# A change to a kernel

A Trainium2 kernel in raw Bass. Each change is traced through the code before it is run; then its result is given, and at the end why.

## The inputs

From the reference program:

~~~python
D_MODEL = 2048
BATCH = 1
SEQ = 512
DEPTH = 1
D_HEAD = 64
N_ATTN_HEADS = D_MODEL // 256
D_VALUE = 2 * D_HEAD
ATTN_WIDTH = N_ATTN_HEADS * D_VALUE
CONV_WIDTH = D_MODEL // 2
CONV_SIZE = 3
Q_BLOCK = 128
ROPE_THETA = 10000.0
NORM_EPS = 1e-5
DEEPNORM_ALPHA = (2.0 * DEPTH) ** 0.25
DEEPNORM_BETA = (8.0 * DEPTH) ** -0.25
SEG_WIDTHS = (ATTN_WIDTH, ATTN_WIDTH, ATTN_WIDTH, ATTN_WIDTH,
              CONV_WIDTH, CONV_WIDTH, CONV_WIDTH, CONV_WIDTH,
              D_MODEL, D_MODEL)
IN_WIDTH = sum(SEG_WIDTHS)
SEG_SPLITS = tuple(int(v) for v in np.cumsum(SEG_WIDTHS)[:-1])
kernel_name = "hybrid_diffattn_shortconv_gated_deepnorm"
_drawn_inputs = setup_inputs
def setup_inputs(seed: int = 0) -> dict:
    key = jax.random.key(seed)
    ks = jax.random.split(key, 20)
    f32 = jnp.float32
    L, D = DEPTH, D_MODEL
    nrm = lambda k, shape: jax.random.normal(k, shape, f32)
    x = nrm(ks[0], (BATCH, SEQ, D))
    c = nrm(ks[1], (BATCH, D))
    positions = jnp.broadcast_to(jnp.arange(SEQ, dtype=jnp.int32), (BATCH, SEQ))
    w_mod = nrm(ks[2], (L, D, 3 * D)) * (0.2 * D ** -0.5)
    b_mod = nrm(ks[3], (L, 3 * D)) * 0.02
    col_scale = jnp.concatenate([
        jnp.full((w,), DEEPNORM_BETA if i in (2, 6) else 1.0, f32)
        for i, w in enumerate(SEG_WIDTHS)])
    w_in = nrm(ks[4], (L, D, IN_WIDTH)) * (D ** -0.5) * col_scale
    lq1 = nrm(ks[5], (L, D_HEAD)) * 0.1
    lk1 = nrm(ks[6], (L, D_HEAD)) * 0.1
    lq2 = nrm(ks[7], (L, D_HEAD)) * 0.1
    lk2 = nrm(ks[8], (L, D_HEAD)) * 0.1
    subln_gain = 1.0 + 0.02 * nrm(ks[9], (L, D_VALUE))
    conv_w = nrm(ks[10], (L, CONV_SIZE, CONV_WIDTH)) * (CONV_SIZE ** -0.5)
    w_proj_a = nrm(ks[11], (L, ATTN_WIDTH, D)) * (DEEPNORM_BETA * ATTN_WIDTH ** -0.5)
    w_proj_b = nrm(ks[12], (L, CONV_WIDTH, D)) * (DEEPNORM_BETA * CONV_WIDTH ** -0.5)
    w_out = nrm(ks[13], (L, D, D)) * (DEEPNORM_BETA * D ** -0.5)
    ln_gain = 1.0 + 0.02 * nrm(ks[14], (L, D))
    ln_bias = 0.02 * nrm(ks[15], (L, D))
    return {"x": x, "c": c, "positions": positions, "w_mod": w_mod, "b_mod": b_mod,
            "w_in": w_in, "lambda_q1": lq1, "lambda_k1": lk1, "lambda_q2": lq2,
            "lambda_k2": lk2, "subln_gain": subln_gain, "conv_w": conv_w,
            "w_proj_a": w_proj_a, "w_proj_b": w_proj_b, "w_out": w_out,
            "ln_gain": ln_gain, "ln_bias": ln_bias}
def setup_inputs(seed=0):
    import zlib
    import numpy as np
    out = dict(_drawn_inputs(seed))
    spreads = {}
    factors = {'b_mod': 8.0,
     'lambda_q1': 200.0,
     'lambda_k1': 8.0,
     'lambda_q2': 8.0,
     'lambda_k2': 8.0,
     'subln_gain': 111.29,
     'conv_w': 4.026,
     'w_proj_a': 3.367,
     'w_proj_b': 4.109,
     'ln_gain': 21.425,
     'ln_bias': 21.331}
    for name, (base, spread) in spreads.items():
        noise = np.random.default_rng([zlib.crc32(name.encode()), seed]).standard_normal(out[name].shape)
        drawn = base * np.exp(spread * noise) if base else spread * noise
        out[name] = __import__('jax').numpy.asarray(drawn.astype(out[name].dtype))
    for name, factor in factors.items():
        out[name] = (out[name] * factor).astype(out[name].dtype)
    return out
~~~

## The kernel

This version passes the check below. Parts that the changes do not touch are left out, as marked.

~~~python
from contextlib import ExitStack
import numpy as np
import concourse.bass as bass
from concourse import mybir
F32 = mybir.dt.float32
F32R = mybir.dt.float32r
I32 = mybir.dt.int32
ALU = mybir.AluOpType
ACT = mybir.ActivationFunctionType
AX = mybir.AxisListType
P = 128
D = 2048
T = 512
KT = D // P
HEADS = 8
DH = 64
SEG = 1024
NT = T // P
COLS = 512
GATE_A, GATE_B = 8 * SEG, 8 * SEG + D
EPS = 1e-5
ALPHA = 2.0 ** 0.25
LAMBDA_INIT = 0.8 - 0.6
BIG = 3.0e38
RAW_START = 4
BASE = 1
GROUPS = 8
G_COLS = 2 * P
MOD_CHUNKS = 4
MOD_STEPS = 4
SCALE_SLOTS = 8
SHIFT_SLOTS = 4
SHIFTS = D // COLS
SCALE_STEPS = GROUPS * MOD_CHUNKS * MOD_STEPS
V_COLS = (896, 896, 1024, 1600)
V_FIRST = tuple(c * 5 // 8 for c in V_COLS)
LEAD = 3
SLOTS = 4
HC_HALVES, HC_BLOCKS = 16, 2
MERGE_HALVES, MERGE_BLOCKS = 12, 2
OUT_HALVES, OUT_BLOCKS = 8, 1
MERGES = D // COLS
G2 = GROUPS * 2 + 2
Q0 = G2 + 8
HEAD0 = Q0 + 8
FIRST_BLOCKS = 2
G_TILES = 3
SPILLED = 12
ENDS = SPILLED // 4
A0, A_BLOCK0 = HEAD0 + HEADS * HC_HALVES - HC_HALVES // 2, FIRST_BLOCKS + HEADS * HC_BLOCKS
A_END0 = A0 + MERGE_HALVES
A_END_BLOCK = A_BLOCK0 + MERGE_BLOCKS
B0, B_BLOCK0 = A_END0 + 4 * ENDS, A_END_BLOCK + ENDS
BIAS_PIECES = 6
SHIFT_BEFORE = (G2 + 2, G2 + 5, Q0 + 1, Q0 + 5)
O0, O_BLOCK0 = B0 + MERGES * MERGE_HALVES, B_BLOCK0 + MERGES * MERGE_BLOCKS
HALVES = O0 + (D // COLS) * OUT_HALVES
PHASE_TILES = ((3, 2), (1, 0))
SCORE_AT = {(0, 3): (0, 0), (0, 2): (1, 0), (1, 3): (2, 0), (1, 2): (3, 0),
            (0, 1): (0, 0), (0, 0): (0, 256), (1, 1): (1, 0), (1, 0): (1, 256)}
TURNED_AT = {3: (0, 0), 2: (1, 0), 0: (1, 384), 1: (2, 0)}
PROB_AT = {3: 0, 2: 512, 0: 896, 1: 1024}
PACKED = 1280
C_IDENT, C_MASK, C_FREQ, C_SIGN, C_WIDTH = 0, 128, 256, 257, 258
def constants():
    c = np.zeros((P, C_WIDTH), np.float32)
    c[:, C_IDENT:C_IDENT + P] = np.eye(P)
    q, k = np.meshgrid(np.arange(P), np.arange(P), indexing="ij")
    c[:, C_MASK:C_MASK + P] = np.where(k <= q, BIG, -BIG)
    freq = (10000.0 ** (-np.arange(0, DH, 2) / DH)).astype(np.float32)
    c[:, C_FREQ] = np.tile(freq, 4)
    c[:, C_SIGN] = np.where((np.arange(P) // 32) % 2 == 0, -1.0, 1.0)
    return c
def decoder_block(nc, x, xT, cT, positions, w_mod, b_mod, b_cols, w_in, lams, gain, conv_w, w_tail,
                  ln_gain, ln_bias, consts, out):
    ctx = ExitStack()
    with ctx:
        def sb(name, shape, dt=F32, scope=None):
            return (scope or ctx).enter_context(nc.sbuf_tensor(name, shape, dt))
        def sem(name):
            return ctx.enter_context(nc.semaphore(name))
# ... lines 82 to 86 left out
        gain_col, eps_col, one_col = cols3[:, 0:1], cols3[:, 1:2], cols3[:, 2:3]
# ... lines 88 to 99 left out
        raw = sb("raw", [P, 2, 4, COLS])
# ... lines 101 to 106 left out
        sin = sb("sin", [P, T])
        def stage(name_shapes):
            scope = ExitStack()
            made = [sb(n, s, d, scope) for n, s, d in name_shapes]
            scope.close()
            return made
        with ExitStack() as place:
            mod_sum = sb("mod_sum", [P, 2, 2, COLS], F32, place)
# ... lines 115 to 121 left out
        x_in, w_mod_in, lam_in = stage([("x_in", [P, KT, T], F32),
                                        ("w_mod_in", [P, SHIFT_SLOTS * MOD_STEPS * COLS], F32),
                                        ("lam_in", [P, 4, DH], F32)])
# ... lines 125 to 141 left out
        acc = ctx.enter_context(nc.psum_tensor("acc", [P, 4, COLS], F32))
        sc = ctx.enter_context(nc.psum_tensor("sc", [P, 3, 512], F32))
        misc = ctx.enter_context(nc.psum_tensor("misc", [P, 512], F32))
        g_raw = nc.dram_tensor("g_raw", (SPILLED * P, T), F32, kind="Internal").ap().rearrange(
            "(n p) t -> p n t", p=P)
        def scale_in(c):
            at = (c % SCALE_SLOTS) * MOD_STEPS * G_COLS
            return w_mod_in[:, at:at + MOD_STEPS * G_COLS].rearrange("p (k c) -> p k c", k=MOD_STEPS)
        def shift_in(d):
            at = (d % SHIFT_SLOTS) * MOD_STEPS * COLS
            return w_mod_in[:, at:at + MOD_STEPS * COLS].rearrange("p (k c) -> p k c", k=MOD_STEPS)
        def scores(m, t, first, last):
            b, c0 = SCORE_AT[m, t]
            return misc[:, c0 + first:c0 + last] if b == 3 else sc[:, b, c0 + first:c0 + last]
        ident = cst[:, C_IDENT:C_IDENT + P]
        mask = cst[:, C_MASK:C_MASK + P]
        b_in = sem("b_in")
        small_in = sem("small_in")
        ones_set = sem("ones_set")
        c_in = sem("c_in")
        x_landed = [sem("x_landed0"), sem("x_landed1")]
        bias_in = sem("bias_in")
        sums_clear = sem("sums_clear")
        scale_landed = [sem(f"scale_landed{s}") for s in range(SCALE_SLOTS)]
        shift_landed = [sem(f"shift_landed{s}") for s in range(SHIFT_SLOTS)]
        mod_step = sem("mod_step")
        shift_ready = sem("shift_ready")
        u2_full = sem("u2_full")
# ... lines 170 to 185 left out
        raw_landed = [sem("raw_landed0"), sem("raw_landed1")]
# ... lines 187 to 226 left out
        SMALL = 5
        block = ctx.enter_context(nc.Block())
        @block.gpsimd
        def _(pool):
            def store(n, first, tiles, source):
                pool.dma_start(g_raw[:, first:first + tiles, :], source).then_inc(g_stored[n], 16)
            for n in range(4):
                pool.wait_ge(bank_drained[n], 1 + BASE)
# ... lines 235 to 242 left out
            def gate_piece(i, m):
                pool.wait_ge(gate_free, i * 4 + (m + 1))
                pool.dma_start(gate_in[:, :],
                               w_mod[bass.ds(i * (2 * P) + (m // 2) * P, P),
                                     2 * D + (m % 2) * (D // 2):2 * D + (m % 2 + 1) * (D // 2)]
                               ).then_inc(gate_landed, 16)
            def bias_piece(i, j):
                pool.wait_ge(bias_free, i * BIAS_PIECES + (j + 3))
                pool.dma_start(bias_w[:, :],
                               w_in[bass.ds(i * (2 * P) + (j // 3) * P, P),
                                    GATE_A + (j % 3) * COLS:GATE_A + (j % 3 + 1) * COLS]
                               ).then_inc(bias_landed, 16)
# ... lines 255 to 273 left out
        def _(sp):
            sp.dma_start(c_col[:, :], cT).then_inc(c_in, 16)
            sp.dma_start(b_col[:, :], b_cols).then_inc(b_in, 16)
            def wait_raw(i, per, u):
                sp.wait_ge(lo_ready, i * (2 * per) + (2 * (u - 1) + RAW_START))
            def head_unit(s, col, raw_slot):
                rows = w_in[s * 4 * P:(s + 1) * 4 * P, 0:4 * SEG]
                quarter(rows, col, raw_slot)
            def conv_unit(s, col, raw_slot):
                rows = w_in[s * 4 * P:(s + 1) * 4 * P, 4 * SEG:8 * SEG]
                quarter(rows, col, raw_slot)
            def quarter(rows, col, raw_slot, tiles=4):
                view = rows.rearrange("(k p) (g c) -> p k g c", p=P, g=4)
                for k in range(tiles):
                    sp.dma_start(raw[:, raw_slot, k, :].rearrange("p (g c) -> p g c", g=4),
                                 view[:, k, :, bass.ds(col, P)]).then_inc(raw_landed[raw_slot], 16)
            def scale_chunk(c):
                g, n = divmod(c, MOD_CHUNKS)
                if c >= SCALE_SLOTS:
                    sp.wait_ge(mod_step, MOD_STEPS * (c - SCALE_SLOTS + 1))
                rows = w_mod[n * MOD_STEPS * P:(n + 1) * MOD_STEPS * P, D + g * G_COLS:D + (g + 1) * G_COLS]
                sp.dma_start(scale_in(c), rows.rearrange("(k p) c -> p k c", p=P)
                             ).then_inc(scale_landed[c % SCALE_SLOTS], 16)
            def shift_chunk(d):
                j, n = divmod(d, MOD_CHUNKS)
                if d < SHIFT_SLOTS:
                    sp.wait_ge(mod_step, SCALE_STEPS - MOD_STEPS * (SCALE_SLOTS - 2 * d - 2))
                else:
                    sp.wait_ge(mod_step, SCALE_STEPS + MOD_STEPS * (d - SHIFT_SLOTS + 1))
                rows = w_mod[n * MOD_STEPS * P:(n + 1) * MOD_STEPS * P, j * COLS:(j + 1) * COLS]
                sp.dma_start(shift_in(d), rows.rearrange("(k p) c -> p k c", p=P)
                             ).then_inc(shift_landed[d % SHIFT_SLOTS], 16)
            def plain_unit(w, r, col, i, per, unit):
                wait_raw(i, per, unit)
                sp.dma_start(raw[:, unit % 2], w[r * 4 * P:(r + 1) * 4 * P, bass.ds(col, COLS)].rearrange(
                    "(k p) c -> p k c", p=P)).then_inc(raw_landed[unit % 2], 64)
            for g in range(GROUPS):
                for n in range(MOD_CHUNKS):
                    scale_chunk(g * MOD_CHUNKS + n)
                    if n == 1:
                        sp.dma_start(x_in[:, 2 * g:2 * g + 2, :],
                                     xT[g * 2 * P:(g + 1) * 2 * P, :].rearrange("(k p) t -> p k t", p=P)
                                     ).then_inc(x_landed[g % 2], 16)
                    if n == 2:
                        if g >= 2:
                            wait_raw(0, 0, g)
                        rows = w_in[g * 2 * P:(g + 1) * 2 * P, GATE_A:GATE_A + (4 + G_TILES) * P].rearrange(
                            "(k p) c -> p k c", p=P)
                        sp.dma_start(raw[:, g % 2, 0:2, :], rows[:, :, 0:COLS]).then_inc(raw_landed[g % 2], 32)
                        sp.dma_start(raw[:, g % 2, 2:4, 0:G_TILES * P], rows[:, :, COLS:COLS + G_TILES * P]
                                     ).then_inc(raw_landed[g % 2], 32)
            wait_raw(0, 0, GROUPS)
            sp.dma_start(raw[:, 0, :, :].rearrange("p a (b c) -> p (a b) c", c=P),
                         w_in[:, GATE_A + (4 + G_TILES) * P:GATE_A + (5 + G_TILES) * P].rearrange(
                             "(k p) c -> p k c", p=P)).then_inc(raw_landed[0], 64)
            shift_chunk(0)
            shift_chunk(1)
            def gate_unit(r):
                plain_unit(w_in, r, GATE_A + 2 * COLS, 0, 0, G2 // 2 + r)
            def first_unit(r):
                wait_raw(0, 0, Q0 // 2 + r)
                head_unit(r, 0, (Q0 // 2 + r) % 2)
            gate_unit(0)
            shift_chunk(2)
            shift_chunk(3)
            sp.dma_start(cst[:, :], consts).then_inc(small_in, 16)
            sp.dma_start(sin[:, :].bitcast(I32), positions.broadcast_to([P, T])).then_inc(small_in, 16)
            sp.dma_start(conv_col[:, :], conv_w).then_inc(small_in, 16)
            sp.dma_start(gain_col[:, :], gain).then_inc(small_in, 16)
            sp.dma_start(lam_in[:, :, :].rearrange("p a d -> p (a d)"),
                         lams.broadcast_to([P, 4 * DH])).then_inc(small_in, 16)
            gate_unit(1)
            shift_chunk(4)
            gate_unit(2)
            for d in (5, 6, 7):
                shift_chunk(d)
            gate_unit(3)
            for d in (8, 9, 10):
                shift_chunk(d)
            first_unit(0)
            shift_chunk(11)
            shift_chunk(12)
            first_unit(1)
            shift_chunk(13)
            shift_chunk(14)
            first_unit(2)
            shift_chunk(15)
            first_unit(3)
            with sp.Fori(0, HEADS - 1) as i:
                for s in range(8):
                    unit = HEAD0 // 2 + s
                    wait_raw(i, 8, unit)
                    if s < 4:
# ... lines 367 to 388 left out
            for t in range(NT):
                for n in range(2):
                    cols = slice(n * V_FIRST[t], V_COLS[t] if n else V_FIRST[t])
                    sp.wait_ge(y_ready, 2 * t + n + 1)
                    sp.dma_start(out[t * P:(t + 1) * P, cols], res[:, t, cols]).then_inc(stored, 16)
                if t < NT - 1:
                    sp.wait_ge(pool_ready, t + 1)
                    sp.dma_start(out[t * P:(t + 1) * P, V_COLS[t]:D], res[:, t, V_COLS[t]:D]
                                 ).then_inc(stored, 16)
            sp.wait_ge(stored, 16 * 3 * NT)
        @block.scalar
        def _(act):
            def copy(dst, src):
                return act.activation(dst, src, ACT.Copy)
            def round_raw(f, i, per):
                unit = f // 2
                act.wait_ge(raw_landed[unit % 2], i * (16 * per) + 64 * (unit // 2 + 1))
                width = G_TILES * P if f < 2 * GROUPS and f % 2 else COLS
                copy(w_hi[:, f % SLOTS, :, 0:width],
                     raw[:, unit % 2, 2 * (f % 2):2 * (f % 2) + 2, 0:width]).then_inc(hi_ready, 1)
            def round_at(first, i, per, s):
                act.wait_ge(half_done, i * per + (first + s - LEAD + BASE))
                round_raw(first + s, i, per)
# ... lines 412 to 426 left out
                    act.wait_ge(bank_drained[n], i * 2 + (1 + FIRST_BLOCKS + BASE))
                    for g in range(4):
                        to = g ^ 1
                        ins = copy(turned[32 * to:32 * to + 32, :], plain[32 * g:32 * g + 32, :])
                    ins.then_inc(qk_swapped, 1)
            act.sem_inc(rms_ready, BASE)
            round_raw(0, 0, 0)
            round_raw(1, 0, 0)
            for g in range(GROUPS):
                act.wait_ge(mod_ready, g + 1)
                act.wait_ge(x_landed[g % 2], 16 * (g // 2 + 1))
                for k in (2 * g, 2 * g + 1):
                    act.activation(act_hi[:, k, :], x_in[:, k, :], ACT.Identity,
                                   scale=mod[:, KT + k:KT + k + 1]).then_inc(u_ready, 1)
                for f in (2 * g + 2, 2 * g + 3):
                    if f < SLOTS:
                        round_raw(f, 0, 0)
                    else:
                        round_at(f, 0, 0, 0)
            def drain_gates(block, last):
                dst = gate[:, :].rearrange("p (n t) -> p n t", n=4) if block == 0 else g_out
                if block:
                    act.wait_ge(g_stored[1], 16)
                    act.wait_ge(g_stored[2], 16)
                for n in range(4):
                    if n < 3:
                        act.wait_ge(bank_full[n], block + 1)
                    else:
                        act.wait_ge(half_done, last + 1 + BASE)
                    copy(dst[:, n, :], acc[:, n, :]).then_inc(bank_drained[n], 1)
            def add_shift(p):
                act.wait_ge(shift_ready, p // 2 + 1)
                act.wait_ge(half_done, G2 + p + 1 + BASE)
                for k in (2 * p, 2 * p + 1):
                    for dst in (act_hi, x_in):
                        ins = act.activation(dst[:, k, :], x_in[:, k, :], ACT.Identity,
                                             scale=mod[:, KT + k:KT + k + 1], bias=mod[:, k:k + 1])
                    ins.then_inc(u2_full, 1)
            round_at(G2, 0, 0, 0)
            drain_gates(0, 2 * GROUPS - 2)
            round_at(G2, 0, 0, 1)
            act.wait_ge(half_done, 2 * GROUPS + BASE)
            for n in range(G_TILES):
                ins = copy(g_out[:, n, :], sc[:, n, :])
            ins.then_inc(sc_drained, 1)
            round_at(G2, 0, 0, 2)
            round_at(G2, 0, 0, 3)
            act.wait_ge(half_done, G2 + BASE)
            copy(g_out[:, G_TILES, :], misc[:, :]).then_inc(o_drained, 1)
            for s in (4, 5, 6):
                round_at(G2, 0, 0, s)
            add_shift(0)
            round_at(G2, 0, 0, 7)
            add_shift(1)
            round_at(Q0, 0, 0, 0)
            round_at(Q0, 0, 0, 1)
            add_shift(2)
            round_at(Q0, 0, 0, 2)
            add_shift(3)
            drain_gates(1, Q0 - 1)
            round_at(Q0, 0, 0, 3)
            round_at(Q0, 0, 0, 4)
            add_shift(4)
            round_at(Q0, 0, 0, 5)
            add_shift(5)
            round_at(Q0, 0, 0, 6)
            round_at(Q0, 0, 0, 7)
            add_shift(6)
            add_shift(7)
            round_at(HEAD0, 0, 0, 0)
            act.wait_ge(lam_sem, 1)
            act.activation(lam_exp[:, :], lam_dot[:, :], ACT.Exp).then_inc(lam_sem, 1)
            for n, table in enumerate((cos, sin)):
                act.wait_ge(trig_ready, n + 1)
                act.activation(table[:, :], table[:, :], ACT.Sin).then_inc(sin_done, 1)
            act.wait_ge(sums_clear, 1)
            act.dma_start(gate[0:1, :], b_mod[0:1, 2 * D:3 * D]).then_inc(bias_in, 16)
            def attend_and_convolve(i, s):
# ... lines 505 to 517 left out
                if s == 4:
                    act.wait_ge(v_turned, i + 1 + BASE)
                    act.wait_ge(o_done, i + BASE)
                    copy(v_tok[:, :], misc[:, :]).then_inc(v_ready, 1)
                if s == 6:
                    act.wait_ge(p_turned, i + 1 + BASE)
                    act.wait_ge(o_done, i + BASE)
                    copy(prob_t[:, 0:512], sc[:, 0, :])
                    copy(prob_t[:, 512:1024], sc[:, 1, :])
                    copy(prob_t[:, 1024:1280], sc[:, 2, 0:256]).then_inc(pt_ready, 1)
                if s == 7:
                    act.wait_ge(o_done, i + 1 + BASE)
                    act.wait_ge(ya_done, i + BASE)
                    copy(o_f[:, :], misc[:, :])
                    act.activation(sq_hi[:, :], misc[:, :], ACT.Square)
                    act.activation(o_sq[:, :], misc[:, :], ACT.Square).then_inc(o_drained, 1)
                    act.wait_ge(bank_full[0], i * 2 + (2 + FIRST_BLOCKS))
                    act.wait_ge(yb_done, i + BASE)
# ... lines 536 to 622 left out
        def _(dve):
            count = [0, 0]
            def own(ins):
                ins.then_inc(step, 1)
                count[1] += 1
            def settle(i=0, per=0):
                dve.wait_ge(step, i * per + (count[0] + count[1]))
            def close(per, times=1):
                assert per == count[1], (per, count)
                count[0] += per * times
                count[1] = 0
            def lo_half(first, i, per, s):
                dve.wait_ge(hi_ready, i * per + (first + s + 1))
                f = first + s
                width = G_TILES * P if f < 2 * GROUPS and f % 2 else COLS
                ins = dve.tensor_tensor(w_lo[:, f % SLOTS, :, 0:width],
                                        raw[:, (f // 2) % 2, 2 * (f % 2):2 * (f % 2) + 2, 0:width],
                                        w_hi[:, f % SLOTS, :, 0:width].bitcast(F32), ALU.subtract)
                ins.then_inc(lo_ready, 1)
            for events in (qk_ready, ya_done, yb_done, p_ready, h_ready, *bank_drained):
                dve.sem_inc(events, BASE)
            dve.sem_inc(lo_ready, RAW_START)
            dve.sem_inc(gate_free, 1)
            dve.sem_inc(bias_free, 3)
            own(dve.memset(eps_col[:, :], EPS))
            dve.memset(one_col[:, :], 1.0).then_inc(ones_set, 1)
            dve.wait_ge(c_in, 16)
            def sum_chunk(q, n, rows, width):
                for a in range(MOD_STEPS):
                    e = MOD_STEPS * (MOD_CHUNKS * q + n) + a
                    dst = mod_sum[:, q % 2, a % 2, 0:width]
                    scale = c_col[:, MOD_STEPS * n + a:MOD_STEPS * n + a + 1]
                    if n == 0 and a < 2:
                        if q >= 2:
                            dve.wait_ge(mod_reduced, q - 1)
                        dve.tensor_scalar(dst, rows[:, a, :], scale, None, ALU.mult).then_inc(mod_step, 1)
                    else:
                        dve.wait_ge(mod_step, e - 1)
                        dve.scalar_tensor_tensor(dst, rows[:, a, :], scale, dst, ALU.mult, ALU.add
                                                 ).then_inc(mod_step, 1)
            def scale_sums(g, n):
                c = MOD_CHUNKS * g + n
                dve.wait_ge(scale_landed[c % SCALE_SLOTS], 16 * (c // SCALE_SLOTS + 1))
                sum_chunk(g, n, scale_in(c), G_COLS)
            def shift_sums(d):
                j, n = divmod(d, MOD_CHUNKS)
                dve.wait_ge(shift_landed[d % SHIFT_SLOTS], 16 * (d // SHIFT_SLOTS + 1))
                sum_chunk(GROUPS + j, n, shift_in(d), COLS)
            def scale_columns(g):
                dve.wait_ge(b_in, 16)
                dve.wait_ge(mod_reduced, g + 1)
                dve.scalar_tensor_tensor(mod[:, KT + 2 * g:KT + 2 * g + 2], misc[:, 2 * g:2 * g + 2], 1.0,
                                         b_col[:, KT + 2 * g:KT + 2 * g + 2], ALU.add, ALU.add
                                         ).then_inc(mod_ready, 1)
            def shift_columns(j):
                dve.wait_ge(mod_reduced, GROUPS + j + 1)
                four = slice(4 * j, 4 * j + 4)
                ins = dve.tensor_tensor(mod[:, four], sc[:, 0, four], b_col[:, four], ALU.add)
                ins.then_inc(shift_ready, 1)
            def scaled_lo(g):
                dve.wait_ge(x_landed[g % 2], 16 * (g // 2 + 1))
                dve.wait_ge(mod_ready, g + 1)
                for k in (2 * g, 2 * g + 1):
                    dve.wait_ge(u_ready, k + 1)
                    dve.scalar_tensor_tensor(act_lo[:, k, :], x_in[:, k, :], mod[:, KT + k:KT + k + 1],
                                             act_hi[:, k, :].bitcast(F32), ALU.mult, ALU.subtract
                                             ).then_inc(u_lo_ready, 1)
            def shifted_lo(p):
                for k in (2 * p, 2 * p + 1):
                    dve.wait_ge(u2_full, k + 1)
                    dve.tensor_tensor(act_lo[:, k, :], x_in[:, k, :], act_hi[:, k, :].bitcast(F32),
                                      ALU.subtract).then_inc(u2_lo_ready, 1)
            def lambda_dots():
                own(dve.tensor_tensor(lam_in[:, 0, :], lam_in[:, 0, :], lam_in[:, 1, :], ALU.mult))
                own(dve.tensor_tensor(lam_in[:, 2, :], lam_in[:, 2, :], lam_in[:, 3, :], ALU.mult))
                settle()
                own(dve.tensor_reduce(lam_dot[:, 0:1], lam_in[:, 0, :], AX.X, ALU.add))
                dve.tensor_reduce(lam_dot[:, 1:2], lam_in[:, 2, :], AX.X, ALU.add).then_inc(lam_sem, 1)
            ang, turns = gate[:, 0:T], gate[:, T:2 * T]
            def angles():
                own(dve.tensor_copy(ang, sin[:, :].bitcast(I32)))
                settle()
                own(dve.tensor_scalar(ang, ang, cst[:, C_FREQ:C_FREQ + 1], None, ALU.mult))
                settle()
            def bring_down(table, shift):
                two_pi = (6.28125, 1.9340515136718750e-03, 1.2556659146447340e-06)
                magic = 1.5 * 2.0 ** 23
                own(dve.tensor_scalar(turns, ang, 1.0 / (2 * np.pi), shift, ALU.mult, ALU.add))
                settle()
                own(dve.tensor_scalar(turns, turns, magic, magic, ALU.add, ALU.subtract))
                settle()
                own(dve.scalar_tensor_tensor(table[:, :], turns, -two_pi[0], ang, ALU.mult, ALU.add))
                settle()
                for part in two_pi[1:]:
                    own(dve.scalar_tensor_tensor(table[:, :], turns, -part, table[:, :], ALU.mult, ALU.add))
                    settle()
                own(dve.tensor_scalar(table[:, :], table[:, :], shift * 2 * np.pi, 3.1415925, ALU.add, ALU.min))
                settle()
                dve.tensor_scalar(table[:, :], table[:, :], -3.1415925, None, ALU.max).then_inc(trig_ready, 1)
            own(dve.memset(cos[:, 0:P], 1.0 / P))
            settle()
            own(dve.tensor_copy(mean_mat[:, :], cos[:, 0:P]))
            for n in range(MOD_CHUNKS):
                scale_sums(0, n)
            lo_half(0, 0, 0, 0)
            lo_half(1, 0, 0, 0)
            for g in range(GROUPS):
                if g < GROUPS - 1:
                    scale_sums(g + 1, 0)
                scale_columns(g)
                scaled_lo(g)
                if g < GROUPS - 1:
                    scale_sums(g + 1, 1)
                lo_half(2 * g + 2, 0, 0, 0)
                if g < GROUPS - 1:
                    scale_sums(g + 1, 2)
                lo_half(2 * g + 3, 0, 0, 0)
                if g < GROUPS - 1:
                    scale_sums(g + 1, 3)
            def lo_g(s):
                lo_half(G2, 0, 0, s)
            def lo_q(s):
                lo_half(Q0, 0, 0, s)
            lo_g(0)
            shift_sums(0)
            lo_g(1)
            shift_sums(1)
            shift_sums(2)
            lo_g(2)
            shift_sums(3)
            lo_g(3)
            shift_sums(4)
            shift_sums(5)
            lo_g(4)
            shift_sums(6)
            lo_g(5)
            shift_columns(0)
            shift_sums(7)
            lo_g(6)
            shift_sums(8)
            shifted_lo(0)
            lo_g(7)
            shift_sums(9)
            shifted_lo(1)
            lo_q(0)
            shift_columns(1)
            shift_sums(10)
            lo_q(1)
            shift_sums(11)
            shifted_lo(2)
            lo_q(2)
            shift_sums(12)
            shifted_lo(3)
            lo_q(3)
            shift_sums(13)
            lo_q(4)
            shift_columns(2)
            shift_sums(14)
            lo_q(5)
            shifted_lo(4)
            shift_sums(15)
            shifted_lo(5)
            lo_q(6)
            lo_q(7)
            shift_columns(3)
            dve.wait_ge(shift_ready, SHIFTS)
            dve.sem_inc(pt_ready, BASE)
            shifted_lo(6)
            shifted_lo(7)
            dve.wait_ge(small_in, 16 * SMALL)
            lambda_dots()
            dve.wait_ge(g_stored[0], 16)
            angles()
            bring_down(cos, 0.25)
            lo_half(HEAD0, 0, 0, 0)
            bring_down(sin, 0.0)
            dve.memset(gate[:, :], 0.0).then_inc(sums_clear, 1)
            for s in range(1, LEAD):
                lo_half(HEAD0, 0, 0, s)
            dve.wait_ge(lam_sem, 2)
            own(dve.tensor_scalar(neg_lam[:, :], lam_exp[:, 1:2], -LAMBDA_INIT, None, ALU.add))
            settle()
# ... lines 805 to 814 left out
            def bias_sum(i, j):
                dst = bias_acc[:, (j % 3) * COLS:(j % 3 + 1) * COLS]
                dve.wait_ge(bias_landed, i * (16 * BIAS_PIECES) + 16 * (j + 1))
                dve.wait_ge(bias_free, i * BIAS_PIECES + (j + 1))
                dve.scalar_tensor_tensor(dst, bias_w[:, :], mod[:, bass.ds(i * 2 + j // 3, 1)], dst,
                                         ALU.mult, ALU.add).then_inc(bias_free, 1)
            HC_STEPS = 26
            def rotate(i, settle_hc):
                dve.wait_ge(o_done, i + BASE)
                for n, (plain, turned, dst) in enumerate(((q_raw, q_rot, q_f), (k_raw, k_rot, k_f))):
                    dve.wait_ge(qk_swapped, i * 2 + n + 1)
                    own(dve.tensor_tensor(plain[:, :], plain[:, :], cos[:, :], ALU.mult))
                    own(dve.tensor_tensor(turned[:, :], turned[:, :], sin[:, :], ALU.mult))
                    settle_hc()
                    dve.tensor_tensor(dst[:, :], plain[:, :], turned[:, :], ALU.add).then_inc(qk_ready, 1)
            def attend_and_convolve(i, s, settle_hc, base):
                if s % 2 == 1:
# ... lines 832 to 835 left out
                    dve.scalar_tensor_tensor(dst, gate_in[:, :], c_col[:, bass.ds(i * 2 + m // 2, 1)],
                                             dst, ALU.mult, ALU.add).then_inc(gate_free, 1)
                if s in (2, 4):
                    phase = (s - 2) // 2
# ... lines 840 to 931 left out
            def split_y(y):
                for k in range(HEADS):
                    own(dve.tensor_copy(y_hi[:, k, :], y[:, k, :]))
                for k in range(HEADS):
                    dve.wait_ge(step, count[0] + count[1] - HEADS + 1 + k)
                    dve.tensor_tensor(y_lo[:, k, :], y[:, k, :], y_hi[:, k, :].bitcast(F32), ALU.subtract
                                      ).then_inc(y_split, 1)
            def gate_a(first_tile, full, full3, sigmoids=None):
                for n in range(4):
                    if n < 3:
                        dve.wait_ge(bank_full[n], full)
                    else:
                        dve.wait_ge(half_done, full3)
                    if sigmoids is not None:
                        dve.wait_ge(bank_drained[n], sigmoids)
                    else:
                        dve.wait_ge(sig_ready, first_tile + n + 1)
                    tile = h[:, first_tile + n, :]
                    dve.tensor_tensor(tile, acc[:, n, :], tile, ALU.mult).then_inc(bank_drained[n], 1)
# ... lines 951 to 955 left out
            for s in range(2, MERGE_HALVES):
# ... lines 957 to 959 left out
                if s == 9:
                    dve.wait_ge(bias_reduced, 1)
                    dve.tensor_copy(mod[:, KT:KT + SPILLED], misc[:, 0:SPILLED]).then_inc(bias_ready, 1)
            gate_a(SPILLED, A_BLOCK0 + 2, A0 + MERGE_HALVES + BASE, A_BLOCK0 + 1 + BASE)
            for e in range(ENDS):
# ... lines 965 to 975 left out
            def h_lo(k):
                dve.wait_ge(h_hi_ready, k + 1)
                dve.tensor_tensor(act_lo[:, k, :], h[:, k, :], act_hi[:, k, :].bitcast(F32), ALU.subtract
                                  ).then_inc(h_split, 1)
# ... lines 980 to 1002 left out
            OUT_STEPS = 2 * NT
            def residual(i, tiles, base):
                cols = bass.ds(i * COLS, COLS)
                for t in tiles:
# ... lines 1007 to 1018 left out
                for t in tiles:
                    dve.wait_ge(step, base + (count[0] + count[1] - (len(tiles) - 1)))
                    own(dve.bn_stats(stats[:, t, bass.ds(i, 1), :].rearrange("p a b -> p (a b)"),
                                     res[:, t, cols]))
# ... lines 1023 to 1049 left out
        def _(pe):
            def three(dst, a_hi, a_lo, b_hi, b_lo, first, last):
                pe.matmul(dst, a_hi, b_hi, start=first, stop=False)
                pe.matmul(dst, a_hi, b_lo, start=False, stop=False)
                return pe.matmul(dst, a_lo, b_hi, start=False, stop=last)
            def half(first, i, per, s, block0, blocks, at, n_halves, m_hi, m_lo, tokens=False):
                pe.wait_ge(lo_ready, i * per + (first + s + 1 + RAW_START))
                slot = (first + s) % SLOTS
                for n in range(4):
                    if at == 0:
                        pe.wait_ge(bank_drained[n], i * blocks + block0 + BASE)
                    for kk in range(2):
                        k = 2 * at + kk
                        cols = slice(n * P, (n + 1) * P)
                        ends = at == 0 and kk == 0, at == n_halves - 1 and kk == 1
                        if tokens:
                            ins = three(acc[:, n, :], m_hi[:, k, cols], m_lo[:, k, cols],
                                        w_hi[:, slot, kk, :], w_lo[:, slot, kk, :], *ends)
                        else:
                            ins = three(acc[:, n, :], w_hi[:, slot, kk, cols], w_lo[:, slot, kk, cols],
                                        m_hi[:, k, :], m_lo[:, k, :], *ends)
                    if n == 3:
                        ins.then_inc(half_done, 1)
                    elif at == n_halves - 1:
                        ins.then_inc(bank_full[n], 1)
            def gate_half(g):
                f = 2 * g + 1
                pe.wait_ge(lo_ready, f + 1 + RAW_START)
                for n in range(G_TILES):
                    cols = slice(n * P, (n + 1) * P)
                    for kk in range(2):
                        k = 2 * g + kk
                        ins = three(sc[:, n, :], w_hi[:, f % SLOTS, kk, cols], w_lo[:, f % SLOTS, kk, cols],
                                    act_hi[:, k, :], act_lo[:, k, :], k == 0, k == KT - 1)
                ins.then_inc(half_done, 1)
            for events in (v_turned, o_done, p_turned, scores_done, half_done):
                pe.sem_inc(events, BASE)
            pe.wait_ge(ones_set, 1)
            def reduce_sums(q, tiles, dst):
                pe.wait_ge(mod_step, (q + 1) * MOD_CHUNKS * MOD_STEPS)
                for n in range(tiles):
                    for a in range(2):
                        ins = pe.matmul(dst[:, n:n + 1], mod_sum[:, q % 2, a, n * P:(n + 1) * P],
                                        one_col[:, :], start=(a == 0), stop=(a == 1))
                ins.then_inc(mod_reduced, 1)
            for g in range(GROUPS):
                reduce_sums(g, 2, misc[:, 2 * g:2 * g + 2])
                if g:
                    gate_half(g - 1)
                pe.wait_ge(u_lo_ready, 2 * g + 2)
                half(0, 0, 0, 2 * g, 0, 0, g, 8, act_hi, act_lo)
            gate_half(GROUPS - 1)
            for a in range(2):
                f = G2 - 2 + a
# ... lines 1104 to 1109 left out
                                act_hi[:, k, :], act_lo[:, k, :], k == 0, k == KT - 1)
                ins.then_inc(half_done, 1)
            for f in range(G2, HEAD0):
                if f in SHIFT_BEFORE:
                    j = SHIFT_BEFORE.index(f)
                    pe.wait_ge(sc_drained, 1)
                    reduce_sums(GROUPS + j, 4, sc[:, 0, 4 * j:4 * j + 4])
                if f < Q0:
                    half(G2, 0, 0, f - G2, 1, 0, f - G2, 8, act_hi, act_lo)
                else:
                    pe.wait_ge(u2_lo_ready, 2 * (f - Q0) + 2)
                    half(Q0, 0, 0, f - Q0, 2, 0, f - Q0, 8, act_hi, act_lo)
            def attend(i, s):
                if s == 1:
# ... lines 1124 to 1207 left out
            for t in range(NT):
# ... lines 1209 to 1218 left out
                else:
                    ins.then_inc(half_done, SLOTS)
def kernel(x, c, positions, w_mod, b_mod, w_in, lambda_q1, lambda_k1, lambda_q2, lambda_k2,
           subln_gain, conv_w, w_proj_a, w_proj_b, w_out, ln_gain, ln_bias):
# ... lines 1223 to 1244 left out
    for name, v in arrays.items():
        v = np.ascontiguousarray(v)
        sent[f"in_{name}"] = v
        ins[name] = nc.dram_tensor(f"in_{name}", v.shape, mybir.dt.from_np(v.dtype), kind="ExternalInput").ap()
    out = nc.dram_tensor("out", (T, D), F32, kind="ExternalOutput").ap()
# ... lines 1250 to 1253 left out
~~~

## The check

Each version is built for the chip and then run in the instruction-level simulator with its race detector on. The run must end, and the outputs must be finite and agree with the reference within bounds. A version can fail by a data race, a semaphore race, a deadlock, NaN or inf, wrong values, a read of memory that it has not written, or a refusal by the build. The simulator fills memory that was never written with NaN and refuses most reads of bytes that still belong to an earlier tile.

## Change 1, to the kernel above

~~~diff
--- before.py
+++ after.py
@@ -52,7 +52,7 @@
 A_END_BLOCK = A_BLOCK0 + MERGE_BLOCKS
 B0, B_BLOCK0 = A_END0 + 4 * ENDS, A_END_BLOCK + ENDS
 BIAS_PIECES = 6
-SHIFT_BEFORE = (G2 + 2, G2 + 5, Q0 + 1, Q0 + 5)
+SHIFT_BEFORE = (G2 + 1, G2 + 4, G2 + 7, Q0 + 3)
 O0, O_BLOCK0 = B0 + MERGES * MERGE_HALVES, B_BLOCK0 + MERGES * MERGE_BLOCKS
 HALVES = O0 + (D // COLS) * OUT_HALVES
 PHASE_TILES = ((3, 2), (1, 0))
@@ -159,7 +159,7 @@
         small_in = sem("small_in")
         ones_set = sem("ones_set")
         c_in = sem("c_in")
-        x_landed = [sem("x_landed0"), sem("x_landed1")]
+        x_landed = [sem(f"x_landed{g}") for g in range(GROUPS)]
         bias_in = sem("bias_in")
         sums_clear = sem("sums_clear")
         scale_landed = [sem(f"scale_landed{s}") for s in range(SCALE_SLOTS)]
@@ -307,32 +307,40 @@
                 wait_raw(i, per, unit)
                 sp.dma_start(raw[:, unit % 2], w[r * 4 * P:(r + 1) * 4 * P, bass.ds(col, COLS)].rearrange(
                     "(k p) c -> p k c", p=P)).then_inc(raw_landed[unit % 2], 64)
-            for g in range(GROUPS):
-                for n in range(MOD_CHUNKS):
-                    scale_chunk(g * MOD_CHUNKS + n)
-                    if n == 1:
-                        sp.dma_start(x_in[:, 2 * g:2 * g + 2, :],
-                                     xT[g * 2 * P:(g + 1) * 2 * P, :].rearrange("(k p) t -> p k t", p=P)
-                                     ).then_inc(x_landed[g % 2], 16)
-                    if n == 2:
-                        if g >= 2:
-                            wait_raw(0, 0, g)
-                        rows = w_in[g * 2 * P:(g + 1) * 2 * P, GATE_A:GATE_A + (4 + G_TILES) * P].rearrange(
-                            "(k p) c -> p k c", p=P)
-                        sp.dma_start(raw[:, g % 2, 0:2, :], rows[:, :, 0:COLS]).then_inc(raw_landed[g % 2], 32)
-                        sp.dma_start(raw[:, g % 2, 2:4, 0:G_TILES * P], rows[:, :, COLS:COLS + G_TILES * P]
-                                     ).then_inc(raw_landed[g % 2], 32)
+            def x_pair(g):
+                sp.dma_start(x_in[:, 2 * g:2 * g + 2, :],
+                             xT[g * 2 * P:(g + 1) * 2 * P, :].rearrange("(k p) t -> p k t", p=P)
+                             ).then_inc(x_landed[g], 16)
+            def pair_unit(g):
+                if g >= 2:
+                    wait_raw(0, 0, g)
+                rows = w_in[g * 2 * P:(g + 1) * 2 * P, GATE_A:GATE_A + (4 + G_TILES) * P].rearrange(
+                    "(k p) c -> p k c", p=P)
+                sp.dma_start(raw[:, g % 2, 0:2, :], rows[:, :, 0:COLS]).then_inc(raw_landed[g % 2], 32)
+                sp.dma_start(raw[:, g % 2, 2:4, 0:G_TILES * P], rows[:, :, COLS:COLS + G_TILES * P]
+                             ).then_inc(raw_landed[g % 2], 32)
+            for c in range(MOD_CHUNKS):
+                scale_chunk(c)
+            x_pair(0)
+            pair_unit(0)
+            for g in range(1, GROUPS):
+                scale_chunk(g * MOD_CHUNKS)
+                scale_chunk(g * MOD_CHUNKS + 1)
+                x_pair(g)
+                scale_chunk(g * MOD_CHUNKS + 2)
+                pair_unit(g)
+                scale_chunk(g * MOD_CHUNKS + 3)
             wait_raw(0, 0, GROUPS)
             sp.dma_start(raw[:, 0, :, :].rearrange("p a (b c) -> p (a b) c", c=P),
                          w_in[:, GATE_A + (4 + G_TILES) * P:GATE_A + (5 + G_TILES) * P].rearrange(
                              "(k p) c -> p k c", p=P)).then_inc(raw_landed[0], 64)
-            shift_chunk(0)
-            shift_chunk(1)
             def gate_unit(r):
                 plain_unit(w_in, r, GATE_A + 2 * COLS, 0, 0, G2 // 2 + r)
             def first_unit(r):
                 wait_raw(0, 0, Q0 // 2 + r)
                 head_unit(r, 0, (Q0 // 2 + r) % 2)
+            shift_chunk(0)
+            shift_chunk(1)
             gate_unit(0)
             shift_chunk(2)
             shift_chunk(3)
@@ -342,22 +350,23 @@
             sp.dma_start(gain_col[:, :], gain).then_inc(small_in, 16)
             sp.dma_start(lam_in[:, :, :].rearrange("p a d -> p (a d)"),
                          lams.broadcast_to([P, 4 * DH])).then_inc(small_in, 16)
+            for d in (4, 5, 6):
+                shift_chunk(d)
             gate_unit(1)
-            shift_chunk(4)
+            shift_chunk(7)
             gate_unit(2)
-            for d in (5, 6, 7):
-                shift_chunk(d)
+            shift_chunk(8)
+            shift_chunk(9)
             gate_unit(3)
-            for d in (8, 9, 10):
-                shift_chunk(d)
+            shift_chunk(10)
+            shift_chunk(11)
             first_unit(0)
-            shift_chunk(11)
             shift_chunk(12)
+            shift_chunk(13)
             first_unit(1)
-            shift_chunk(13)
             shift_chunk(14)
+            shift_chunk(15)
             first_unit(2)
-            shift_chunk(15)
             first_unit(3)
             with sp.Fori(0, HEADS - 1) as i:
                 for s in range(8):
@@ -430,15 +439,13 @@
                         ins = copy(turned[32 * to:32 * to + 32, :], plain[32 * g:32 * g + 32, :])
                     ins.then_inc(qk_swapped, 1)
             act.sem_inc(rms_ready, BASE)
-            round_raw(0, 0, 0)
-            round_raw(1, 0, 0)
             for g in range(GROUPS):
                 act.wait_ge(mod_ready, g + 1)
-                act.wait_ge(x_landed[g % 2], 16 * (g // 2 + 1))
+                act.wait_ge(x_landed[g], 16)
                 for k in (2 * g, 2 * g + 1):
                     act.activation(act_hi[:, k, :], x_in[:, k, :], ACT.Identity,
                                    scale=mod[:, KT + k:KT + k + 1]).then_inc(u_ready, 1)
-                for f in (2 * g + 2, 2 * g + 3):
+                for f in (range(SLOTS) if g == 0 else (2 * g + 2, 2 * g + 3)):
                     if f < SLOTS:
                         round_raw(f, 0, 0)
                     else:
@@ -473,26 +480,26 @@
             round_at(G2, 0, 0, 3)
             act.wait_ge(half_done, G2 + BASE)
             copy(g_out[:, G_TILES, :], misc[:, :]).then_inc(o_drained, 1)
-            for s in (4, 5, 6):
-                round_at(G2, 0, 0, s)
+            round_at(G2, 0, 0, 4)
             add_shift(0)
+            round_at(G2, 0, 0, 5)
+            add_shift(1)
+            round_at(G2, 0, 0, 6)
             round_at(G2, 0, 0, 7)
-            add_shift(1)
+            add_shift(2)
             round_at(Q0, 0, 0, 0)
+            add_shift(3)
             round_at(Q0, 0, 0, 1)
-            add_shift(2)
             round_at(Q0, 0, 0, 2)
-            add_shift(3)
+            add_shift(4)
             drain_gates(1, Q0 - 1)
             round_at(Q0, 0, 0, 3)
-            round_at(Q0, 0, 0, 4)
-            add_shift(4)
-            round_at(Q0, 0, 0, 5)
             add_shift(5)
-            round_at(Q0, 0, 0, 6)
-            round_at(Q0, 0, 0, 7)
+            for s in (4, 5, 6):
+                round_at(Q0, 0, 0, s)
             add_shift(6)
             add_shift(7)
+            round_at(Q0, 0, 0, 7)
             round_at(HEAD0, 0, 0, 0)
             act.wait_ge(lam_sem, 1)
             act.activation(lam_exp[:, :], lam_dot[:, :], ACT.Exp).then_inc(lam_sem, 1)
@@ -647,27 +654,27 @@
             own(dve.memset(eps_col[:, :], EPS))
             dve.memset(one_col[:, :], 1.0).then_inc(ones_set, 1)
             dve.wait_ge(c_in, 16)
-            def sum_chunk(q, n, rows, width):
+            def sum_chunk(q, n, rows, width, sums):
                 for a in range(MOD_STEPS):
                     e = MOD_STEPS * (MOD_CHUNKS * q + n) + a
-                    dst = mod_sum[:, q % 2, a % 2, 0:width]
+                    dst = mod_sum[:, q % 2, a % sums, 0:width]
                     scale = c_col[:, MOD_STEPS * n + a:MOD_STEPS * n + a + 1]
-                    if n == 0 and a < 2:
+                    if n == 0 and a < sums:
                         if q >= 2:
                             dve.wait_ge(mod_reduced, q - 1)
                         dve.tensor_scalar(dst, rows[:, a, :], scale, None, ALU.mult).then_inc(mod_step, 1)
                     else:
-                        dve.wait_ge(mod_step, e - 1)
+                        dve.wait_ge(mod_step, e + 1 - sums)
                         dve.scalar_tensor_tensor(dst, rows[:, a, :], scale, dst, ALU.mult, ALU.add
                                                  ).then_inc(mod_step, 1)
             def scale_sums(g, n):
                 c = MOD_CHUNKS * g + n
                 dve.wait_ge(scale_landed[c % SCALE_SLOTS], 16 * (c // SCALE_SLOTS + 1))
-                sum_chunk(g, n, scale_in(c), G_COLS)
+                sum_chunk(g, n, scale_in(c), G_COLS, 2)
             def shift_sums(d):
                 j, n = divmod(d, MOD_CHUNKS)
                 dve.wait_ge(shift_landed[d % SHIFT_SLOTS], 16 * (d // SHIFT_SLOTS + 1))
-                sum_chunk(GROUPS + j, n, shift_in(d), COLS)
+                sum_chunk(GROUPS + j, n, shift_in(d), COLS, 1)
             def scale_columns(g):
                 dve.wait_ge(b_in, 16)
                 dve.wait_ge(mod_reduced, g + 1)
@@ -680,7 +687,7 @@
                 ins = dve.tensor_tensor(mod[:, four], sc[:, 0, four], b_col[:, four], ALU.add)
                 ins.then_inc(shift_ready, 1)
             def scaled_lo(g):
-                dve.wait_ge(x_landed[g % 2], 16 * (g // 2 + 1))
+                dve.wait_ge(x_landed[g], 16)
                 dve.wait_ge(mod_ready, g + 1)
                 for k in (2 * g, 2 * g + 1):
                     dve.wait_ge(u_ready, k + 1)
@@ -724,78 +731,86 @@
             own(dve.tensor_copy(mean_mat[:, :], cos[:, 0:P]))
             for n in range(MOD_CHUNKS):
                 scale_sums(0, n)
+            scale_columns(0)
+            scaled_lo(0)
             lo_half(0, 0, 0, 0)
+            scale_sums(1, 0)
             lo_half(1, 0, 0, 0)
-            for g in range(GROUPS):
-                if g < GROUPS - 1:
-                    scale_sums(g + 1, 0)
+            scale_sums(1, 1)
+            scale_sums(1, 2)
+            lo_half(2, 0, 0, 0)
+            lo_half(3, 0, 0, 0)
+            scale_sums(1, 3)
+            for g in range(1, GROUPS - 1):
+                scale_sums(g + 1, 0)
                 scale_columns(g)
+                scale_sums(g + 1, 1)
                 scaled_lo(g)
-                if g < GROUPS - 1:
-                    scale_sums(g + 1, 1)
                 lo_half(2 * g + 2, 0, 0, 0)
-                if g < GROUPS - 1:
-                    scale_sums(g + 1, 2)
+                scale_sums(g + 1, 2)
                 lo_half(2 * g + 3, 0, 0, 0)
-                if g < GROUPS - 1:
-                    scale_sums(g + 1, 3)
+                scale_sums(g + 1, 3)
             def lo_g(s):
                 lo_half(G2, 0, 0, s)
             def lo_q(s):
                 lo_half(Q0, 0, 0, s)
+            shift_sums(0)
+            scale_columns(GROUPS - 1)
+            scaled_lo(GROUPS - 1)
+            shift_sums(1)
+            lo_g(-2)
+            shift_sums(2)
+            lo_g(-1)
+            shift_sums(3)
             lo_g(0)
-            shift_sums(0)
             lo_g(1)
-            shift_sums(1)
-            shift_sums(2)
             lo_g(2)
-            shift_sums(3)
-            lo_g(3)
             shift_sums(4)
             shift_sums(5)
+            lo_g(3)
+            shift_columns(0)
+            shift_sums(6)
             lo_g(4)
-            shift_sums(6)
+            shift_sums(7)
+            shifted_lo(0)
             lo_g(5)
-            shift_columns(0)
-            shift_sums(7)
+            shifted_lo(1)
+            shift_sums(8)
             lo_g(6)
-            shift_sums(8)
-            shifted_lo(0)
+            shift_sums(9)
             lo_g(7)
-            shift_sums(9)
-            shifted_lo(1)
-            lo_q(0)
             shift_columns(1)
             shift_sums(10)
+            lo_q(0)
+            shifted_lo(2)
+            shift_sums(11)
             lo_q(1)
-            shift_sums(11)
-            shifted_lo(2)
+            shifted_lo(3)
+            shift_sums(12)
             lo_q(2)
-            shift_sums(12)
-            shifted_lo(3)
+            shift_columns(2)
+            shift_sums(13)
             lo_q(3)
-            shift_sums(13)
+            shifted_lo(4)
+            shift_sums(14)
             lo_q(4)
-            shift_columns(2)
-            shift_sums(14)
+            shifted_lo(5)
+            shift_sums(15)
             lo_q(5)
-            shifted_lo(4)
-            shift_sums(15)
-            shifted_lo(5)
             lo_q(6)
-            lo_q(7)
             shift_columns(3)
             dve.wait_ge(shift_ready, SHIFTS)
             dve.sem_inc(pt_ready, BASE)
+            dve.wait_ge(small_in, 16 * SMALL)
+            lambda_dots()
             shifted_lo(6)
             shifted_lo(7)
-            dve.wait_ge(small_in, 16 * SMALL)
-            lambda_dots()
             dve.wait_ge(g_stored[0], 16)
             angles()
             bring_down(cos, 0.25)
+            lo_q(7)
+            bring_down(sin, 0.0)
             lo_half(HEAD0, 0, 0, 0)
-            bring_down(sin, 0.0)
             dve.memset(gate[:, :], 0.0).then_inc(sums_clear, 1)
             for s in range(1, LEAD):
                 lo_half(HEAD0, 0, 0, s)
@@ -1085,15 +1100,15 @@
             for events in (v_turned, o_done, p_turned, scores_done, half_done):
                 pe.sem_inc(events, BASE)
             pe.wait_ge(ones_set, 1)
-            def reduce_sums(q, tiles, dst):
+            def reduce_sums(q, tiles, dst, sums):
                 pe.wait_ge(mod_step, (q + 1) * MOD_CHUNKS * MOD_STEPS)
                 for n in range(tiles):
-                    for a in range(2):
+                    for a in range(sums):
                         ins = pe.matmul(dst[:, n:n + 1], mod_sum[:, q % 2, a, n * P:(n + 1) * P],
-                                        one_col[:, :], start=(a == 0), stop=(a == 1))
+                                        one_col[:, :], start=(a == 0), stop=(a == sums - 1))
                 ins.then_inc(mod_reduced, 1)
             for g in range(GROUPS):
-                reduce_sums(g, 2, misc[:, 2 * g:2 * g + 2])
+                reduce_sums(g, 2, misc[:, 2 * g:2 * g + 2], 2)
                 if g:
                     gate_half(g - 1)
                 pe.wait_ge(u_lo_ready, 2 * g + 2)
@@ -1113,7 +1128,7 @@
                 if f in SHIFT_BEFORE:
                     j = SHIFT_BEFORE.index(f)
                     pe.wait_ge(sc_drained, 1)
-                    reduce_sums(GROUPS + j, 4, sc[:, 0, 4 * j:4 * j + 4])
+                    reduce_sums(GROUPS + j, 4, sc[:, 0, 4 * j:4 * j + 4], 1)
                 if f < Q0:
                     half(G2, 0, 0, f - G2, 1, 0, f - G2, 8, act_hi, act_lo)
                 else:
~~~

### Trace

1. Hunks in order.
 - `SHIFT_BEFORE` becomes (G2+1, G2+4, G2+7, Q0+3), with G2=18, Q0=26, HEAD0=34: (19, 22, 25, 29).
 - `x_landed`: 8 semaphores, one per g.
 - SP: group 0 loads four scale chunks, then x pair 0, then raw unit 0; shift chunks and units are reordered.
 - ACT: the rounding of halves 0 and 1 moves behind group 0's activations; `add_shift` calls are reordered.
 - DVE: `sum_chunk` takes `sums`; shift sums use one accumulator. The order of lo halves, sums, columns and lambda is new. `lo_g(-2)` and `lo_g(-1)` replace the last group's lo halves.
 - PE: `reduce_sums` takes `sums`.

2. Semaphore count. Six are added, against the 256 on the core, of which some are reserved. Named semaphores in the print number some dozens, with lines left out. The total cannot be formed, but nothing suggests it is near the limit.

3. x_landed. SP increments `x_landed[g]` by 16 once. ACT and DVE wait for 16. All eight x pairs are issued (0, then 1 to 7). With one DMA per semaphore, 16 means landed.

4. SP scale order. Chunks 0..3, then for g: 4g, 4g+1, x, 4g+2, pair unit, 4g+3. Chunk c≥8 waits for `mod_step` ≥ 4(c-7). Chunk 8 (g=2) needs 4; chunk 10 needs 12. `pair_unit(2)` has `wait_raw(0,0,2)`: lo_ready ≥ 2+4=6, so lo halves 0 and 1 are done. DVE does these after scale_sums(0), scale_columns(0), scaled_lo(0), all with data loaded before. Chunk 11 needs 16. Then g=3: chunk 12 needs 20, 13 needs 24, 14 needs 28, unit 3 needs lo_ready 8 (lo 0..3), chunk 15 needs 32.
 DVE before lo 2 and 3 needs group 1 chunks 4, 5, 6 and raw unit 1. SP issues all of these without a wait. Each closes.

5. Can ACT and DVE deadlock at group 0? ACT waits mod_ready 1, writes act_hi 0,1, then rounds f=0..3. Round 2 and 3 wait `raw_landed[1]` ≥ 64, from unit 1 in SP group 1, unguarded. DVE: scale_columns(0) waits mod_reduced 1, PE's reduce_sums(0) waits mod_step 16: done. scaled_lo(0) needs u_ready 2. lo_half(0) needs hi_ready 1. Fine. PE `half(0..)` s=0 needs lo_ready 5 and bank_drained BASE. It proceeds.
 ACT g=1: mod_ready 2, x 1, then f=4,5: round_at(4) waits half_done ≥ 4-3+1=2, i.e. half 0; raw_landed[0] ≥128, from unit 2.

6. Middle DVE trips. For g=1: scale_sums(2,0), columns(1), sums(2,1), scaled_lo(1), lo 4, sums(2,2), lo 5, sums(2,3). Chunk 8 needs mod_step 4, chunk 9 needs 8. lo 4 needs unit 2, which needs lo_ready 6. Chunk 10 precedes unit 2. Chunk 11 follows unit 2. For g=6: sums(7,0..3), lo 14, 15. Unit 7 needs lo_ready 11, lo halves 0..11 giving 16: `2*(u-1)+4`=16 for u=7; lo 10, 11 are produced at g=4. Fine.
 For mod_sum reuse, sums(g+1,0) waits mod_reduced ≥ g at q=g+1. At g=6, q=7 waits for 6: reduce(5). PE reaches reduce(5) after half for g=4, half f=8, needing lo_ready 13 (lo 8, made at g=3) and u_lo_ready 10 (g=4). DVE at g=6 has passed these. PE also runs gate_half(3), f=7. The wait before g=6's start on reduce(5) closes.

7. Last group. DVE now does shift_sums(0) before scale_columns(7). q=8, n=0: wait mod_reduced ≥7, i.e. reduce(6). PE gets there after half g=5: u_lo_ready 12 (scaled_lo(5), done), lo f=10 done. Shift chunk 0: SP issues it after unit 8, `wait_raw(0,0,8)`: lo_ready ≥ 18, i.e. 14 lo halves (0..13). lo 12, 13 come at g=5. Unit 7 landed. DVE has lo 14, 15 done at g=6. shift_chunk(0) waits mod_step ≥128-4*6=104; shift_chunk(1) 112. At that time mod_step reaches 128. shift_in(0) occupies columns 0..2047 of 4 KiB-element slots: shift slot size 4*512=2048, scale slot 4*256=1024. Shift 0 overlays scale slots 0,1, chunks 24, 25, needing (26)*4=104. Right. Shift 2: 120; shift 3: 128; shift 4: 132.

8. The race question: does shift_sums(0) write mod_sum[:,0] while group 6's reduction reads? The wait of 7 covers it. shift_sums' single accumulator: n=0,a=0 writes by tensor_scalar; others wait `mod_step, e+1-1 = e`, the previous step complete. e counts from 4(4q+n)+a, and all prior instructions increment once each, so e means all earlier done. For sums=2 the wait is e-1, as before: with dst of e-2 complete, in-order queue. Step q=9,n=0,a=0 waits mod_reduced 8 (reduce(7)). One accumulator `[..,0,..]`; group parity of q alternates. PE reads a=0 only, start and stop True. Legal.

9. lo_g(-2): lo_half(G2,0,0,-2): f=16; hi_ready ≥17; `f < 2*GROUPS` false, so width COLS, slot 0. raw half (16//2)%2=0. lo_g(-1): f=17. These match the old calls at g=7 (lo 2g+2=16, 17). ACT at g=7 rounds 16 and 17. round_at(16) waits half_done 14, i.e. 13 halves: PE order is half 0; half 2, gate 1... after g=0: half0; g=1: gate0, half2; so half_done order is f order. 13 halves (f 0..12) end in half at g=6, needing u_lo 14 and lo 12. Fine. Round 17 needs gate_half(6)= f 13, run after reduce(7), whose mod_step needs 128: done.

10. DVE tail versus SP. Order: shift 0, columns 7, lo7, shift 1, lo 16, shift 2, lo 17, shift 3, lo 18, 19, 20, shift 4, 5, lo 21...
 Before shift 2, SP runs gate_unit(0): unit 9, lo_ready ≥ 2*8+4=20, i.e. 16 lo halves (0..15): done. Shift 2 follows. Small loads follow. Among them `lam_in`, `sin`, cst. Then shift 4 needs mod_step 132, shift_sums(0). Shift 5: 136; shift 6: 140 (shift_sums(2)). Then gate_unit(1), unit 10: lo_ready 22, lo 16, 17. DVE lo 18, 19 need unit 9; lo 20 needs unit 10, and ACT round 20 (half_done ≥18: f 16 done). SP before unit 10 waits 140, which is shift_sums 0..2 done before lo 20. Good.
 Unit 11: after shift 7 (mod_step 144, shift_sums(3) done), lo_ready 24 (lo 18, 19). lo 21 (unit 10), columns 0, shift 6, lo 22 (unit 11). Unit 12 comes after shift 8 (148), 9 (152 = shift_sums(5)) and needs lo_ready 26: lo 20, 21. lo 24 needs unit 12. Shift 10: 156 (sums 6), 11: 160 (sums 7). Unit 13 (first_unit 0) needs lo_ready 28: lo 22, 23.

11. DVE against PE and ACT at columns 0. shift_columns(0) waits mod_reduced 9, run by PE before f=19, after half 18 (lo 18 done) and with mod_step 144: sums 0..3 done. It also needs sc_drained, from ACT after round 19 and half_done 17. ACT has round 19 waiting half_done 17 (f ≤15). drain_gates(0, 14): bank_full and half_done 16. Good. half 18 needs bank_drained 1+1, from drain_gates(0). f=16, 17 write misc as group; misc columns from scale sums were read by scale_columns(7). PE's half 16 starts in misc after gate_half(7), and the printed order has half(7) waiting u_lo_ready 16, which follows scale_columns(7). Order closes.
 shift_sums(4) q=9 waits mod_reduced 8: done. shift_sums(8) q=10 waits 9: done at columns 0. shift_sums(12) q=11 waits 10: columns(1) before. All right.

12. Zeroing of sc bank 0. Columns j write sc[:,0,4j..], start True clears has_written bits only in that bank, and the PSUM skill page says data stays. Each value is a single matmul, so no accumulation is lost. DVE reads sc bank 0 columns while PE might write the next reduction there? reduce(9) needs mod_step 160 (sums 7), after columns(0) in DVE order: sums 7's completion implies columns(0), a DVE instruction earlier in FIFO. reduce(10) needs mod_step 176 = sums(11), after columns(1). reduce(11) needs 192, sums(15), after columns(2). Tracking through mod_step closes if in-order engine completion counts; sum steps carry waits on mod_step, and columns(1) is several instructions earlier. The former order had the same kind of link: sums 7 right after columns(0).

13. ACT and PE shift timing. ACT: round 22, add_shift(0): shift_ready 1 and half_done ≥ 18+0+1+1=20, halves ≤18. add_shift writes act_hi pair p, last read by G2 half p. DVE `shifted_lo(p)` waits u2_full, which implies half G2+p done. add_shift(1): half 19. round 23: half_done 21. round 24, 25: half 21, 22 (half_done 22, 23). add_shift(2): shift_ready 2.
 DVE before columns(1): lo 22, sums 7, shifted 0, lo 23, shifted 1, sums 8, lo 24, sums 9, lo 25. lo 25 needs ACT round 25, half_done ≥23 (f ≤21). PE halves 19..21 need lo 21: done. PE before f=22 runs reduce(9), needing sums 7: done. Columns(1) needs it: fine. lo 24's unit 12 SP needs checked. Unit 12 half pair is f=24, 25. Shift 10, 11 before unit 13.

14. Next DVE part: columns 1, sums 10, lo 26, shifted 2, sums 11, lo 27, shifted 3, sums 12, lo 28, columns 2, ... ACT: add_shift(2) (half 20), round 26 (half_done 24, f≤22), add_shift(3) (half 21), round 27 (half_done 25, f≤23), round 28 (half_done 26, f ≤24), add_shift(4) needs shift_ready 3.
 PE: reduce(10) before f=25 needs sums 11: done before lo 28. lo 28 needs unit 14: SP after shift 12 (164, sums 8), 13 (168, sums 9), lo_ready 30 (lo ≤25). lo 26 needs unit 13 after 10, 11: fine. Shift 14: 172 (sums 10), 15: 176 (sums 11). Unit 15: lo_ready 32 (lo ≤27). Unit 16: lo_ready 34 (lo ≤29). Columns 2 wait PE reduce(10), after half 24: lo 24 done. Good.

15. Then sums 13, lo 29, shifted 4, sums 14, lo 30, shifted 5, sums 15, lo 31, lo 32, columns 3. ACT: add_shift(4) (half 22), drain_gates(1,25): bank_full 2, half 25 done; g_stored waits; round 29 (half_done 27, f≤25), add_shift(5) (half 23), rounds 30, 31, 32, add_shift(6). lo 29 follows ACT's add_shift(4), available after columns(2). Round 30, 31, 32 need halves 26, 27, 28: `u2_lo_ready` 2, 4, 6, from shifted 0..2, and bank_drained 3 from the drain. reduce(11) before f=29 needs sums 15, issued before lo 31. Columns 3 follow half 28. Unit 16 needs lo_ready 34 (lo ≤29). Every wait has an earlier source.

16. Late part. lambda_dots moves before shifted 6, 7; small loads were issued long before. ACT's round 33 waits half_done 31, half 29 (shifted 3). lo 33 after cos angles, HEAD0 lo after sin: ACT issues round 34 before its lambda wait, and bring_down waits on nothing from ACT. `own` counts are order-free. What lies over x_in and lam_in is left out; the reads of both still precede HEAD0's lo half.

17. The riskiest new access is shift_sums(0) writing `mod_sum[:, 0]` before scale_columns(7); `dve.wait_ge(mod_reduced, q - 1)` with q=8 closes it. The single-accumulator chain closes on `e + 1 - sums`. No fault remains in the printed lines; the forecast is a pass.

Verdict before the run: it passes the check (chance of passing: 90 in 100).

### Result

The version passed the check. It also gave the right result on a Trainium2 chip.

## Why change 1 passed

A near version failed with a semaphore race:

~~~text
SemaphoreRace: DVE (I-1639) waits for semaphore $104 x_landed0 >= 16, which can be met by SP (I-203) (incremented it to 16) and also by SP (I-217) (incremented it to 32): on hardware the wait may pass after either.
~~~

From that version to this one:

~~~diff
--- before.py
+++ after.py
@@ -160,5 +160,5 @@
         ones_set = sem("ones_set")
         c_in = sem("c_in")
-        x_landed = [sem("x_landed0"), sem("x_landed1")]
+        x_landed = [sem(f"x_landed{g}") for g in range(GROUPS)]
         bias_in = sem("bias_in")
         sums_clear = sem("sums_clear")
@@ -311,5 +311,5 @@
                 sp.dma_start(x_in[:, 2 * g:2 * g + 2, :],
                              xT[g * 2 * P:(g + 1) * 2 * P, :].rearrange("(k p) t -> p k t", p=P)
-                             ).then_inc(x_landed[g % 2], 16)
+                             ).then_inc(x_landed[g], 16)
             def pair_unit(g):
                 if g >= 2:
@@ -442,5 +442,5 @@
             for g in range(GROUPS):
                 act.wait_ge(mod_ready, g + 1)
-                act.wait_ge(x_landed[g % 2], 16 * (g // 2 + 1))
+                act.wait_ge(x_landed[g], 16)
                 for k in (2 * g, 2 * g + 1):
                     act.activation(act_hi[:, k, :], x_in[:, k, :], ACT.Identity,
@@ -688,5 +688,5 @@
                 ins.then_inc(shift_ready, 1)
             def scaled_lo(g):
-                dve.wait_ge(x_landed[g % 2], 16 * (g // 2 + 1))
+                dve.wait_ge(x_landed[g], 16)
                 dve.wait_ge(mod_ready, g + 1)
                 for k in (2 * g, 2 * g + 1):
~~~

Group 0's `x_pair(0)` now follows chunks 0 to 3, and the easiest thing to break was its completion count. SP holds `x_pair(2)` back only by chunk 9's wait, `mod_step` ≥ 8. DVE reaches `scaled_lo(0)` after all 16 steps of group 0, so the group 2 transfer can be in flight, or landed, before that wait.

In the near version both pairs increment `x_landed[0]`. Its message names the two increments, to 16 and to 32, as either able to meet DVE's wait for `x_landed0 >= 16`. Here `x_landed[g]` gives each pair its own semaphore, and `wait_ge(x_landed[g], 16)` in ACT and DVE can be met by that pair alone.

The Trainium skill's DMA page states the rule: one semaphore per in-flight slot, because engine increments of two DMAs in flight can mix before the first has fully landed.

The first kernel shared the semaphores and passed. There `x_in` for group 0 was issued before chunks 2 and 3, whose landings DVE awaited before `scaled_lo(0)`. The checker likely took those landings as proof that the x pair had landed. That pass settles nothing about the chip. The near version on a chip: not run. The version with eight semaphores gave the right result on one.

The trace in hindsight. The forecast was right. Step 3 decided it: one increment of 16 on each `x_landed[g]`. It did not trace `x_pair(2)` against `scaled_lo(0)`, and step 17 named `mod_sum` as riskiest instead. Step 13 is false in "round 24, 25: half 21, 22 (half_done 22, 23)": with BASE = 1, the waits of 22 and 23 mean halves through 20 and 21, as that step later says for round 25. Step 6 is false in "Unit 7 needs lo_ready 11": `wait_raw(0, 0, 7)` waits for 16, which is 12 lo halves (0 to 11) above `RAW_START`, as the rest of that sentence computes. Step 7's "4 KiB-element slots" is false too: a shift slot holds 2048 elements, the size that step itself gives next. None of these slips changes the forecast. Step 11's account of halves 16 and 17 in `misc` rested partly on left-out lines, and step 2 formed no semaphore total; the build and the passing run settle both for this version.

To carry over. When a DMA is moved later in its queue, check for each semaphore it shares with a later DMA whether that DMA's increment is ordered after the wait for the earlier count, or after the increments which that wait counts; if it is ordered after neither, and the waiting engine has no other proof that the earlier DMA has landed, the wait can be met by either increment, and a semaphore of its own for each transfer in flight cures that.
